# A change to a kernel

A Trainium2 kernel in raw Bass. Each change is traced through the code before it is run; then its result is given, and at the end why.

## The inputs

From the reference program:

~~~python
D_MODEL = 1024
BATCH = 1
SEQ = 512
DEPTH = 2
CHUNK = 64
N_MIXERS = 2
EPS = 1e-6
RET_HEADS = 4
RET_QK_DIM = D_MODEL // RET_HEADS
RET_V_DIM = 2 * D_MODEL // RET_HEADS
RET_QK_WIDTH = RET_HEADS * RET_QK_DIM
RET_WIDTH = RET_HEADS * RET_V_DIM
ROPE_BASE = 10000.0
ATT_HEADS = 16
ATT_HEAD_DIM = 2 * D_MODEL // ATT_HEADS
ATT_WIDTH = ATT_HEADS * ATT_HEAD_DIM
LEFT_CHUNKS = 8
BAND = (LEFT_CHUNKS + 1) * CHUNK
MAX_REL = 2 * CHUNK
N_RET_LAYERS = (DEPTH + 1) // 2
N_ATT_LAYERS = DEPTH // 2
DEPTH_2 = 1
D_MIX = 1024
GDN_HEADS = 4
GDN_HEAD_DIM = 128
GDN_WIDTH = 512
GDN_CONV = 4
GDN_CHUNK = 64
DSA_HEADS = 4
DSA_HEAD_DIM = 64
DSA_WIDTH = 256
DSA_Q_RANK = 256
DSA_KV_RANK = 128
IDX_HEADS = 4
IDX_DIM = 64
DSA_TOPK_MAX = 256
Q_BLOCK = 128
CONV_CH = 256
CONV_WIDTH = 31
MEM_LEN = 256
XA_HEADS = 4
XA_HEAD_DIM = 128
XA_WIDTH = 512
D_FF = 4 * D_MODEL
N_IN = 3 * GDN_WIDTH + GDN_WIDTH + 2 * GDN_HEADS + DSA_Q_RANK + DSA_KV_RANK + IDX_DIM + IDX_HEADS + 2 * CONV_CH
def setup_inputs(seed=0):
    out = dict(first_inputs(seed))
    for name, value in second_inputs(seed + 1).items():
        if name != "x":
            out[name + "_2"] = value
    return out
def setup_inputs(seed=0):
    import zlib
    import numpy as np
    out = dict(_drawn_inputs(seed))
    spreads = {}
    factors = {'att_q_g': 6.611,
     'att_k_g': 7.118,
     'norm_mix_2': 3.734,
     'gdn_norm_2': 8.0,
     'dsa_q_norm_2': 8.0,
     'dsa_k_norm_2': 8.0,
     'conv_dw_b_2': 6.028,
     'conv_ln_g_2': 28.724,
     'conv_ln_b_2': 22.474,
     'norm_mem_2': 8.0,
     'norm_cross_2': 8.0,
     'xa_q_norm_2': 8.0,
     'xa_k_norm_2': 8.0,
     'norm_mlp_2': 12.751}
    for name, (base, spread) in spreads.items():
        noise = np.random.default_rng([zlib.crc32(name.encode()), seed]).standard_normal(out[name].shape)
        drawn = base * np.exp(spread * noise) if base else spread * noise
        out[name] = __import__('jax').numpy.asarray(drawn.astype(out[name].dtype))
    for name, factor in factors.items():
        out[name] = (out[name] * factor).astype(out[name].dtype)
    return out
~~~

## The kernel

This version passes the check below. Parts that the changes do not touch are left out, as marked.

~~~python
from contextlib import ExitStack
import numpy as np
import concourse.bass as bass
from concourse import mybir
ALU = mybir.AluOpType
ACT = mybir.ActivationFunctionType
AX = mybir.AxisListType
F32 = mybir.dt.float32
F32R = mybir.dt.float32r
I32 = mybir.dt.int32
P = 128
D = 1024
S = 512
KT = D // P
NT = S // P
# ... lines 16 to 18 left out
RH, RQK, RV = 4, 256, 512
AH, AD = 16, 128
# ... lines 21 to 28 left out
RING = 4
# ... lines 30 to 68 left out
    def done(self, name=None):
        self.count += 1
        if name is not None:
            self.marks[name] = (self.count, self.loop)
        return self.sem, 1
# ... lines 74 to 80 left out
    def at(self, name, i=None):
        value, loop = self.known.get(name, (1, None))
        if loop is None:
            return self.sem, value
        per, start, first = self.known["loop " + loop]
        return self.sem, (i - first) * per + value
# ... lines 87 to 95 left out
def build(nc, ins, out, known):
    ctx = ExitStack()
    with ctx:
        def sb(name, shape, dt=F32, where=ctx):
            return where.enter_context(nc.sbuf_tensor(name, shape, dt))
        def sem(name):
            return ctx.enter_context(nc.semaphore(name))
# ... lines 103 to 115 left out
        hh = sb("hh", [P, KT, S], F32R)
        hl = sb("hl", [P, KT, S], F32R)
# ... lines 118 to 124 left out
        wh = sb("wh", [P, RING, KT, P], F32R)
        wl = sb("wl", [P, RING, KT, P], F32R)
# ... lines 127 to 133 left out
        acc = [ctx.enter_context(nc.psum_tensor(f"acc{b}", [P, S], F32)) for b in range(2)]
        sc = [ctx.enter_context(nc.psum_tensor(f"sc{b}", [P, S], F32)) for b in range(2)]
        ob = [ctx.enter_context(nc.psum_tensor(f"ob{b}", [P, S], F32)) for b in range(2)]
        st = ctx.enter_context(nc.psum_tensor("st", [P, S], F32))
        bc = ctx.enter_context(nc.psum_tensor("bc", [P, S], F32))
        raw_full = [sem(f"raw_full{s}") for s in range(RING)]
        high_done = sem("high_done")
        split_done = sem("split_done")
        unit_used = sem("unit_used")
# ... lines 143 to 151 left out
        PE = Steps(sem("tensor_steps"), known.get("PE", {}))
        AC = Steps(sem("scalar_steps"), known.get("AC", {}))
        V = Steps(sem("vector_steps"), known.get("V", {}))
        G = Steps(sem("gpsimd_steps"), known.get("G", {}))
        VG = Steps(sem("gate_sums"), known.get("VG", {}))
        PA = Steps(sem("ada_products"), known.get("PA", {}))
# ... lines 158 to 160 left out
        def at(name, shape, offset, dt=F32):
            size = 4
            for n in shape[1:]:
                size *= n
            assert offset + size <= REGION, (name, offset + size)
            return nc.alloc_sbuf_tensor_at(name, shape, dt, offset=region + offset)
        KB = 1024
        Yh = at("Yh", [P, 16, S], 0, F32R)
        Yl = at("Yl", [P, 16, S], 32 * KB, F32R)
        W = 64 * KB
        ada_w0 = [at(f"ada_w0{n}", [P, KT, S], n * 16 * KB) for n in range(4)]
        ADA_PART = [(1, 0), (0, 0), (1, 4), (0, 4)]
        ada_g0 = at("ada_g0", [P, KT, D], 0)
        x_tok = at("x_tok", [P, NT, D], W)
        ada_accg = at("ada_accg", [P, D], W + 39 * KB)
        ada_acc1 = at("ada_acc1", [P, 3 * D], W)
        ada_w1 = at("ada_w1", [P, 2, 3 * D], W + 12 * KB)
        q_ = at("ret_q", [P, 2, S], W)
        k_ = at("ret_k", [P, 2, S], W + 4 * KB)
# ... lines 180 to 185 stand in the diff
        sin_ = at("sin", [P, S], W + 37 * KB)
        ang = at("ang", [P, S], W + 24 * KB)
        pos = at("pos", [P, S], W + 26 * KB, I32)
        o_ = [q_[:, 0, :], q_[:, 1, :], k_[:, 0, :], k_[:, 1, :]]
        aq = at("att_q", [P, 2, S], W)
        ak = at("att_k", [P, 2, S], W + 4 * KB)
# ... lines 192 to 198 stand in the diff
        ph = at("mix_first_high", [P, KT, S], W, F32R)
        pl = at("mix_first_low", [P, KT, S], W + 16 * KB, F32R)
# ... lines 201 to 284 left out
        KOFF = [0, 512, 896, 1152]
        U = {}
# ... lines 287 to 293 left out
        def product(e, bank, u, c, rhs_high, rhs_low, start=True, stop=True, k1=KT, inputs=None, late=None, hook=None):
            s = c % RING
            e.wait_ge(split_done, u + 1)
            for k in range(k1):
                if inputs is not None:
                    e.wait_ge(*V.at(f"{inputs}h{k}"))
                if late is not None and late[0] == k:
                    e.wait_ge(*late[1])
# ... lines 302 to 305 left out
                if k == k1 - 1:
                    last.then_inc(unit_used, 1)
                if hook is not None:
                    hook(k)
        def feat(e, bank, u, c, inputs=None):
            product(e, bank, u, c, lambda k: hh[:, k, :], lambda k: hl[:, k, :], inputs=inputs)
        def pair(e, u, c, inputs=None, free=None, high=None, low=None, hooks={}):
# ... lines 313 to 316 left out
            for n, (b, k) in enumerate(order):
# ... lines 318 to 320 left out
                if k == 0:
                    e.wait_ge(split_done, u + b + 1)
# ... lines 323 to 329 left out
                if k == KT - 1:
                    last.then_inc(unit_used, 1)
        def tok(e, u, c, tag, free, lh=hh, ll=hl, tiles=NT, between=None, banks=acc):
            s = c % RING
            assert s % 2 == 0
            e.wait_ge(split_done, u + 2)
            for t in range(tiles):
                if t % 2 == 0:
                    e.wait_ge(*free[t // 2])
                o = banks[t // 2][:, (t % 2) * 256:(t % 2 + 1) * 256].rearrange("p (a n) -> p a n", a=2)
                for k in range(KT):
                    h, l = lh[:, k, t * P:(t + 1) * P], ll[:, k, t * P:(t + 1) * P]
                    e.matmul(o, h, wh[:, s:s + 2, k, :], start=(k == 0), stop=False)
                    e.matmul(o, h, wl[:, s:s + 2, k, :], start=False, stop=False)
                    last = e.matmul(o, l, wh[:, s:s + 2, k, :], start=False, stop=(k == KT - 1))
                if t == tiles - 1:
                    last.then_inc(unit_used, 2)
                elif t % 2 == 1:
                    last.then_inc(*PE.done(tag))
                if between is not None and t in between:
                    between[t]()
# ... lines 351 to 404 left out
        def norm_vector(e, tag, g, bias=None, xin=None, normed=None, hhi=None, hlo=None, n=S):
            xin, normed, hhi, hlo = (xT, hn, hh, hl) if xin is None else (xin, normed, hhi, hlo)
            e.wait_ge(*PE.at(f"{tag}bc"))
            def rest(k):
                e.wait_ge(*AC.at(f"{tag}hi{k}"))
                x, high = normed[:, k, :], hhi[:, k, :].bitcast(F32)
                if bias is None:
                    e.tensor_tensor(hlo[:, k, :], x, high, ALU.subtract).then_inc(*V.done(f"{tag}h{k}"))
                else:
                    e.scalar_tensor_tensor(out=hlo[:, k, :], in0=x, scalar=bias(k), in1=high,
                                           op0=ALU.add, op1=ALU.subtract).then_inc(*V.done(f"{tag}h{k}"))
# ... lines 416 to 431 left out
        def out_squares(e, tag, turns, tiles, before=None):
# ... lines 433 to 445 left out
        def flat_high(e, tag, name, j, g):
            e.wait_ge(*V.at(f"{name}x{j}"))
            e.activation(hh[:, j, :], xT[:, j, :], ACT.Copy, scale=sm(g, j, 1)).then_inc(*AC.done(f"{tag}hi{j}"))
        def flat_add(e, name, j):
            e.wait_ge(unit_used, U[name] + j + 1)
            bank = bc if name == "mix_out" and j == 0 else acc[j % 2]
            e.tensor_tensor(xT[:, j, :], bank[:, :], xT[:, j, :], ALU.add).then_inc(*V.done(f"{name}x{j}"))
        def flat_low(e, tag, j, g):
            e.wait_ge(*AC.at(f"{tag}hi{j}"))
            e.scalar_tensor_tensor(out=hl[:, j, :], in0=xT[:, j, :], scalar=sm(g, j, 1), in1=hh[:, j, :].bitcast(F32),
                                   op0=ALU.mult, op1=ALU.subtract).then_inc(*V.done(f"{tag}h{j}"))
        def out_tensor(e, tag, free, ready, gaps=None, between=None):
            c = U[tag]
            def turn(i):
                for half in range(2):
                    for b in range(2):
# ... lines 462 to 465 left out
                        product(e, ob[b], c + i * 4 + 2 * half + b, c + 2 * half + b,
                                lambda k: Yh[:, 8 * half + k, :], lambda k: Yl[:, 8 * half + k, :],
                                start=(half == 0), stop=(half == 1),
                                hook=None if between is None else lambda k: between(i, half, b, k))
# ... lines 470 to 478 left out
        def out_vector(e, tag, gate, between=None, sums=True):
# ... lines 480 to 482 left out
            with e.Fori(0, KT // 2) as i:
                V.enter(tag, i)
                for b in range(2):
                    x = xT[:, bass.ds(i * 2 + b, 1), :]
                    p = acc[b][:, :].unsqueeze(1)
                    e.wait_ge(unit_used, c + i * 4 + b + 3)
# ... lines 489 to 515 left out
        def _(e):
            def load(u, c, turn, src, k1=KT, n=P, col=0, k0=0):
                s = c % RING
                if c >= RING or not isinstance(turn, int):
                    e.wait_ge(split_done, u - RING + 1)
# ... lines 521 to 523 left out
            def load_ada0(n):
                part, k0 = ADA_PART[n]
                for j in range(KT // 2):
                    e.dma_start(ada_w0[n][:, 2 * j:2 * j + 2, :],
                                rows(ins["ada_w"][0], 2 * j, 2 * j + 2, part * D + k0 * P, S)).then_inc(ada_in[n][j], 16)
# ... lines 529 to 534 left out
            def load_ret(i, js):
                for j in js:
                    part, width, tile = columns_of[j]
# ... lines 538 to 591 left out
        def _(e):
            def split(s, turn, k1=KT):
                u = turn * RING + s
                e.wait_ge(raw_full[s], turn * 16 + 16)
                if not isinstance(turn, int):
                    e.wait_ge(unit_used, u - RING + 1)
                    e.sem_inc(slot_free, 1)
                e.tensor_scalar(wh[:, s, 0:k1, :], raw[:, s, 0:k1, :], 1.0, 1.0, ALU.mult, ALU.mult).then_inc(high_done, 1)
# ... lines 600 to 603 left out
                low.then_inc(split_done, 1)
# ... lines 605 to 612 left out
            def split_high(u):
                s = u % RING
                e.wait_ge(raw_full[s], u // RING * 16 + 16)
                e.wait_ge(unit_used, u - RING + 1)
                e.sem_inc(slot_free, 1)
                e.tensor_scalar(wh[:, s, :, :], raw[:, s, :, :], 1.0, 1.0, ALU.mult, ALU.mult).then_inc(high_done, 1)
            def split_low(u, half):
# ... lines 620 to 623 left out
                if half:
                    low.then_inc(split_done, 1)
# ... lines 626 to 652 left out
            e.wait_ge(unit_used, U["mix"] + len(MIX))
# ... lines 654 to 672 left out
        def _(e):
# ... lines 674 to 692 left out
            def ada_rows(n):
                e.wait_ge(*PA.at(f"rows{n}"))
                e.wait_ge(*(PA.at(f"cols{n - 2}") if n >= 2 else AC.at(f"n0ss{NT - 1}")))
                e.activation(sq[:, n % 2, :], sc[n % 2][:, :], ACT.Copy).then_inc(*AC.done(f"rows{n}"))
# ... lines 697 to 702 left out
            for k in range(KT):
# ... lines 704 to 708 left out
                e.activation(hh[:, k, :], hn[:, k, :], ACT.Identity, bias=mod[:, 0, 0, k:k + 1]).then_inc(*AC.done(f"n0hi{k}"))
            e.dma_start(dec[:, :], ins["decay"][0]).then_inc(decay_in, 16)
            e.dma_start(glev[:, :, :], ins["levels"].rearrange("p (l n) -> p l n", l=LEVELS)).then_inc(levels_in, 16)
            with e.Fori(0, RH) as i:
                AC.enter("ret_scalar", i)
                c = U["ret"] + i * 12
                e.wait_ge(*V.at("r_yl3", i - 1))
# ... lines 716 to 730 stand in the diff
                gate(0)
                gate(1)
                for n in range(4):
# ... lines 734 to 736 left out
                    e.activation((dg if n == 0 else sc[n % 2])[:, :], ob[n % 2][:, :], ACT.Square)\
# ... lines 738 to 745 left out
                e.wait_ge(*V.at("r_s3", i))
# ... lines 747 to 777 left out
            def att_evict(i, t, j):
                c = U["att"] + i * 8
                dst = (aq, ak)[j // 2][:, j % 2, :]
                e.wait_ge(unit_used, c + j + 1)
# ... lines 782 to 784 left out
                e.activation(dst, acc[j % 2][:, :], ACT.Copy,
                             scale=(qk_gain[:, 0:1] if j < 2 else 1.0)).then_inc(*AC.done(f"{t}qk{j}"))
# ... lines 787 to 794 stand in the diff
                    x = aS[:, h, QOFF[n]:QOFF[n] + (n + 1) * P]
                    r = h * 4 + n
# ... lines 797 to 802 left out
            def att_value(i, t, b):
                c = U["att"] + i * 8
# ... lines 805 to 812 stand in the diff
            e.wait_ge(*V.at("n1t0"))
            e.wait_ge(*V.at("mask"))
# ... lines 815 to 824 left out
            with e.Fori(1, AH // 2) as i:
                AC.enter("att_scalar", i, 1)
                att_evict(i, "a", 0)
                att_turned(i, "a", 0, (0, 1))
# ... lines 829 to 831 left out
                att_turned(i, "a", 0, (2, 3))
# ... lines 833 to 851 left out
            e.wait_ge(bias_in[0], 32 * (AH // 2 + 1))
            e.wait_ge(bias_in[1], 32 * (AH // 2))
# ... lines 854 to 861 left out
            def mix_high(k):
                e.wait_ge(*V.at(f"nmt{k}"))
                e.activation(hh[:, k, :], hn[:, k, :], ACT.Copy).then_inc(*AC.done(f"nmhi{k}"))
            def mix_evict(p):
                name, j = MIX[p]
                x = acc[p % 2]
                e.wait_ge(*(V.at(f"nms{p}") if p < 2 else (unit_used, U["mix"] + p + 1)))
# ... lines 869 to 1026 left out
            def dsa_probs(g, h, part):
                if g:
                    e.wait_ge(*PE.at("d_o0"))
                e.wait_ge(*PE.at(f"d_pt{g}{h}{part}"))
                a = 0
                for n in range(*TURNED[part]):
                    w_ = (NT - n) * P
                    e.activation(dP[:, h, KOFF[n]:KOFF[n] + w_], bc[:, a:a + w_], ACT.Copy)\
                     .then_inc(*AC.done(f"d_ptc{g}{h}{part}"))
# ... lines 1036 to 1074 left out
            for t in range(NT):
                e.wait_ge(*PE.at(f"g_vn{t}"))
                e.activation(gvn[:, t % 2, :, :], heads(sc[t % 2]), ACT.Copy).then_inc(*AC.done(f"g_vnc{t}"))
# ... lines 1078 to 1112 left out
            for h in range(XH):
                e.wait_ge(unit_used, U["xa_k"] + 1 + h)
# ... lines 1115 to 1117 left out
            def cross_values(j):
                e.wait_ge(unit_used, U["xa_v"] + 2 + 2 * j)
# ... lines 1120 to 1123 left out
            def cross_query(h):
                e.wait_ge(unit_used, U["xa_q"] + 1 + h)
# ... lines 1126 to 1165 left out
            for half in range(2):
                if half:
                    e.wait_ge(*PE.at("nfbc"))
                    e.activation(fscale[:, :], bc[:, :], ACT.Copy).then_inc(*AC.done("nfscale"))
                    e.wait_ge(unit_used, U["mlp_out0"] + 16)
                with e.Fori(0, 4) as i:
                    AC.enter(f"mlp{half}_scalar", i)
                    for j in range(4):
                        b = j % 2
                        e.wait_ge(unit_used, U[f"mlp_in{half}"] + j + 1 + i * 4)
# ... lines 1176 to 1186 left out
        def _(e):
# ... lines 1188 to 1210 left out
            def ada_turned(n):
                part, k0 = ADA_PART[n]
# ... lines 1213 to 1220 left out
            def first_unit(j, k0, k1):
                u = U["ret"] + j
                bank = (acc[0], acc[1], ob[0], ob[1])[j]
                e.wait_ge(split_done, u + 1)
                for k in range(k0, k1):
                    e.wait_ge(*V.at(f"n0h{k}"))
                    e.matmul(bank[:, :], wh[:, u % RING, k, :], hh[:, k, :], start=(k == 0), stop=False)
                    e.matmul(bank[:, :], wh[:, u % RING, k, :], hl[:, k, :], start=False, stop=False)
                    last = e.matmul(bank[:, :], wl[:, u % RING, k, :], hh[:, k, :], start=False, stop=(k == KT - 1))
                if k1 == KT:
                    last.then_inc(unit_used, 1)
# ... lines 1232 to 1244 left out
            ada_turned(3)
            first_unit(2, 0, 4)
# ... lines 1247 to 1252 stand in the diff
                    pair(e, c, U["ret"], None, [V.at(f"r_g{j + 2}", i - 1) for j in range(2)])
# ... lines 1254 to 1261 stand in the diff
                        e.wait_ge(*V.at(f"r_s{n - 2}", i))
                    for d in range(2):
                        last = e.matmul(sc[n % 2][:, 0:(NT - n) * P], k_[:, d, n * P:(n + 1) * P],
# ... lines 1265 to 1279 stand in the diff
                e.wait_ge(*V.at("r_ss3", i))
                turned_squares(e, dg, st, "r_cols3")
                e.wait_ge(*V.at("r_g1", i))
                feat(e, acc[1], c + 11, U["ret"] + 11)
# ... lines 1284 to 1319 left out
            for n in range(16, 24):
                last = e.matmul(sc[0][:, n:n + 1], ada_acc1[:, n * P:(n + 1) * P], ones[:, 0:1], start=True, stop=True)
            last.then_inc(*PE.done("ada1gate"))
            norm_spread(e, "n1")
            def att_scores(i, t, h, n):
# ... lines 1325 to 1331 left out
                e.matmul(sc[n % 2][:, 0:(n + 1) * P], aq[:, h, n * P:(n + 1) * P], ak[:, h, 0:(n + 1) * P],
                         start=True, stop=True).then_inc(*PE.done(f"{t}sc{h}{n}"))
            def att_turned(i, t, h, n):
                r = h * NT + n
# ... lines 1336 to 1344 stand in the diff
                last.then_inc(*PE.done(f"{t}pt{h}{n}"))
# ... lines 1346 to 1354 stand in the diff
                if n >= 2:
                    e.wait_ge(*V.at(f"{t}sum{n - 2}", i))
                turned_squares(e, sq[:, n % 2, :], (st, bc)[n % 2], f"{t}cols{n}")
            def att_qk(i, t, free, inputs=None):
# ... lines 1359 to 1367 left out
                for j in range(4):
# ... lines 1369 to 1372 left out
                    if t == "a":
# ... lines 1374 to 1381 left out
                        if j == 2:
                            att_values(i, t, 0)
                            att_turned(i, t, 1, 0)
                            att_turned(i, t, 1, 1)
                        if j == 3:
                            att_turned(i, t, 1, 2)
                            att_turned(i, t, 1, 3)
            def att_vg(i, t):
# ... lines 1390 to 1392 left out
                def values_and_spread():
                    if t == "a":
                        att_values(i, t, 1)
                    e.wait_ge(*V.at(f"{t}root", i))
                    spread(e, f"{t}bc0", c0=8)
                tok(e, c + 4, U["att"] + 4, f"{t}v", [AC.at(f"{t}qk2", i), AC.at(f"{t}qk3", i)],
                    between={0: last_sums, 1: values_and_spread})
                e.wait_ge(*V.at(f"{t}k0", i))
# ... lines 1401 to 1411 stand in the diff
            att_qk(0, "p", lambda j: V.at(f"ret_outx{KT - 1}"), "n1")
            att_vg(0, "p")
            with e.Fori(1, AH // 2) as i:
# ... lines 1415 to 1417 left out
                PE.leave(AH // 2 - 1)
            def last_scores():
                att_scores(AH // 2, "z", 1, 2)
# ... lines 1421 to 1433 stand in the diff
                    for b in range(2):
                        if half == 0:
                            e.wait_ge(*(V.at(f"att_outx{n + b - 2}") if n else V.at(f"ag{b}", AH // 2 - 1)))
                        if n == 0 and b == 0:
                            e.wait_ge(*ready[half])
# ... lines 1439 to 1447 stand in the diff
                e.wait_ge(*AC.at(f"att_outsq{KT - 1}"))
                columns(e, sq[:, 1, :], 0, False, "last", f"nmcols{KT - 1}")
# ... lines 1450 to 1563 left out
            for p in range(len(MIX)):
# ... lines 1565 to 1570 left out
                if p >= 4:
# ... lines 1572 to 1576 left out
                    product(e, acc[p % 2], u, u, lambda k: hh[:, k, :], lambda k: hl[:, k, :],
                            hook=second_index if p == 11 else None)
# ... lines 1579 to 1624 left out
            def dsa_scores(g, h, part):
                r0 = h * DD
                i = g * 2 + h
                if part:
                    e.wait_ge(*V.at(f"d_s{i}{part - 1}"))
# ... lines 1630 to 1636 left out
                last.then_inc(*PE.done(f"d_sc{i}{part}"))
            def dsa_transposes(g, h, part):
                e.wait_ge(*V.at(f"d_norm{g}{h}"))
                if part or h:
                    e.wait_ge(*AC.at(f"d_ptc{g}{h}{part - 1}" if part else f"d_ptc{g}02"))
# ... lines 1642 to 1648 left out
                last.then_inc(*PE.done(f"d_pt{g}{h}{part}"))
# ... lines 1650 to 1751 left out
            def mix_out_part(j, ks):
                u = U["mix_out"] + j
                for k in ks:
                    if k == 4:
                        e.wait_ge(split_done, u + 1)
# ... lines 1757 to 1762 left out
                    if k == 3:
                        last.then_inc(unit_used, 1)
# ... lines 1765 to 1815 left out
            def out_flat(name, ready, k1, between=None, late=None):
                e.wait_ge(*ready)
                for j in range(KT):
                    if name == "mix_out" and j < 3:
                        mix_out_part(j, range(4))
                    else:
                        bank = acc[j % 2] if name != "mix_out" else mix_bank[j]
                        if j >= 2:
                            e.wait_ge(*V.at(f"{name}x{j - 2}"))
                        product(e, bank, U[name] + j, U[name] + j, lambda k: Mh[:, k, :], lambda k: Ml[:, k, :], k1=k1,
                                late=late if j == 0 else None)
# ... lines 1827 to 1833 left out
            for h in range(XH):
                u = U["xa_k"] + h
                e.wait_ge(*AC.at(f"m{KT - 2 + h}" if h < 2 else f"x_k{h - 2}"))
                e.wait_ge(split_done, u + 1)
# ... lines 1838 to 1844 left out
                last.then_inc(unit_used, 1)
# ... lines 1846 to 1944 left out
        def _(e):
# ... lines 1946 to 1979 left out
            def ada_mod(n):
                part, k0 = ADA_PART[n]
# ... lines 1982 to 2014 left out
            with e.Fori(0, RH) as i:
                V.enter("ret_vector", i)
                c = U["ret"] + i * 12
                for a, x in ((0, q_), (2, k_)):
                    e.wait_ge(*AC.at(f"r_qk{a + 1}", i))
# ... lines 2020 to 2022 left out
                    step(e, e.tensor_tensor(t2, x2, sin_[:, :], ALU.mult), V)
                    e.tensor_tensor(x1, x1, cos_[:, :], ALU.mult).then_inc(*V.done())
# ... lines 2025 to 2035 stand in the diff
                                           op0=ALU.add, op1=ALU.mult).then_inc(*V.done(f"r_g{n}"))
                gate(0)
                gate(1)
                for n in range(1, 4):
                    e.wait_ge(*AC.at(f"r_sq{n}", i))
                    step(e, e.tensor_tensor(dg[:, :], dg[:, :], sc[n % 2][:, :], ALU.add), V, f"r_ss{n}")
                e.wait_ge(*PE.at("r_cols3", i))
                step(e, e.tensor_reduce(rs[:, 1, 0:NT], st[:, :].rearrange("p (t n) -> p t n", t=NT), AX.X, ALU.add), V)
                step(e, e.tensor_scalar(rs[:, 1, 0:NT], rs[:, 1, 0:NT], 1.0 / RV, EPS, ALU.mult, ALU.add), V)
# ... lines 2045 to 2048 left out
                def rest(n):
                    e.wait_ge(*AC.at(f"r_yh{n}", i))
                    e.tensor_tensor(Yl[:, bass.ds(i * 4 + n, 1), :], o_[n].unsqueeze(1),
                                    Yh[:, bass.ds(i * 4 + n, 1), :].bitcast(F32), ALU.subtract)\
# ... lines 2053 to 2072 left out
            def ret_out_add(n):
                e.wait_ge(unit_used, U["ret_out"] + n // 2 * 4 + n % 2 + 3)
# ... lines 2075 to 2110 left out
            def att_scores(i, t, h, n):
                x = aS[:, h, QOFF[n]:QOFF[n] + (n + 1) * P]
                r = h * 4 + n
                e.wait_ge(*PE.at(f"{t}sc{h}{n}", i))
# ... lines 2115 to 2129 left out
            def att_out_value(i, t, h):
                e.wait_ge(*PE.at(f"{t}o{h}", i))
                e.scalar_tensor_tensor(out=ay[:, h, :], in0=sc[h][:, :], scalar=0.5, in1=ag[:, h, :],
                                       op0=ALU.mult, op1=ALU.mult).then_inc(*V.done(f"{t}y{h}"))
            def att_low(pair, i, t, h):
                e.wait_ge(*AC.at(f"{t}yh{h}", i))
# ... lines 2136 to 2145 stand in the diff
                e.tensor_reduce(rs[:, 1, 4 * n:4 * n + 4], (st, bc)[n % 2][:, :].rearrange("p (t n) -> p t n", t=NT),
                                AX.X, ALU.add).then_inc(*V.done(f"{t}sum{n}"))
            def att_roots(i, t):
                e.wait_ge(*V.last())
                step(e, e.tensor_scalar(rs[:, 1, 0:16], rs[:, 1, 0:16], 1.0 / AD, EPS, ALU.mult, ALU.add), V)
                roots(e, 0, 16, f"{t}root")
                step(e, e.tensor_scalar(rs[:, 0, 0:8], rs[:, 0, 0:8], AD ** -0.5, None, ALU.mult), V)
# ... lines 2153 to 2158 left out
                                       op0=ALU.add, op1=ALU.mult).then_inc(*V.done(f"{t}g{h}"))
            def att_second(i, t):
# ... lines 2161 to 2166 stand in the diff
                att_normalize(i, t, 0)
                att_gate(i, t, 1)
# ... lines 2169 to 2175 left out
            att_second(0, "p")
            with e.Fori(1, AH // 2) as i:
# ... lines 2178 to 2187 stand in the diff
                att_key(i, "a", 0)
                att_low(i - 1, i, "a", 1)
# ... lines 2190 to 2198 stand in the diff
                                       op0=ALU.mult, op1=ALU.add).then_inc(*V.done(f"att_outx{n}"))
            def att_out_sum(n):
# ... lines 2201 to 2206 left out
            def first_low(n):
                e.wait_ge(*AC.at(f"nphi{n}"))
                e.scalar_tensor_tensor(out=pl[:, n, :], in0=xT[:, n, :], scalar=sm("norm_mix", n, 1),
                                       in1=ph[:, n, :].bitcast(F32), op0=ALU.mult, op1=ALU.subtract).then_inc(*V.done(f"nph{n}"))
# ... lines 2211 to 2221 left out
            def mix_low(k):
                e.wait_ge(*AC.at(f"nmhi{k}"))
                e.tensor_tensor(hl[:, k, :], hn[:, k, :], hh[:, k, :].bitcast(F32), ALU.subtract).then_inc(*V.done(f"nmh{k}"))
            def mix_scaled(p):
                e.wait_ge(*V.at("nmscale"))
                e.wait_ge(unit_used, U["mix"] + p + 1)
# ... lines 2228 to 2251 left out
            def conv_tap(j, k):
                w_ = small[:, cw + j * CONVW + CONVW - 1 - k:cw + j * CONVW + CONVW - k]
                if k == 0:
                    e.wait_ge(*V.at(f"c_in{j}"))
                    e.tensor_scalar(co[:, j, :], sc[j][:, :], w_, None, ALU.mult).then_inc(*V.done(f"c_{k}{j}"))
# ... lines 2257 to 2321 left out
            def bank(x):
# ... lines 2323 to 2339 left out
            def centre():
                e.wait_ge(*PE.at("c_mbc"))
                for j in range(2):
                    e.tensor_tensor(co[:, j, :], co[:, j, :], bc[:, :], ALU.subtract).then_inc(*V.done(f"c_centered{j}"))
# ... lines 2344 to 2427 left out
            e.wait_ge(unit_used, U["mix"] + len(MIX))
            for t in (2, 3, 0, 1):
                gdn_rows(t, "g_kq", sc + ob, gQKT, "g_QKT")
            def dsa_scores(g, h, part):
                i = g * 2 + h
                e.wait_ge(*PE.at(f"d_sc{i}{part}"))
                if g:
                    e.wait_ge(*PE.at(f"d_pt0{h}{(1, 2, 2)[part]}"))
                a = 0
                for n in range(*SCORES[part]):
# ... lines 2438 to 2441 left out
                    e.scalar_tensor_tensor(out=x, in0=st[:, a:a + w_], scalar=dsc[:, col:col + 1], in1=m,
                                           op0=ALU.mult, op1=ALU.add).then_inc(*V.done(f"d_s{i}{part}"))
# ... lines 2444 to 2517 left out
            def scaled(t):
                e.wait_ge(*PE.at(f"g_obc{t}"))
                e.scalar_tensor_tensor(out=goz[:, t, :, :], in0=goz[:, t, :, :], scalar=gc[:, 14, 0:1],
                                       in1=bank(sc[t % 2]), op0=ALU.mult, op1=ALU.mult).then_inc(*V.done(f"g_y{t}"))
            def low(t):
                e.wait_ge(*AC.at(f"g_hi{t}"))
                e.tensor_tensor(Ml[:, 0:GH, t * P:(t + 1) * P], goz[:, t, :, :],
                                Mh[:, 0:GH, t * P:(t + 1) * P].bitcast(F32), ALU.subtract).then_inc(*V.done(f"g_lo{t}"))
            for t in range(NT - 1):
                e.wait_ge(*PE.at(f"g_U{t}"))
                if t == 0:
                    e.tensor_copy(gst[0][:, :, :], bank(acc[0])).then_inc(*V.done("g_S0"))
# ... lines 2530 to 2739 left out
~~~

## The check

Each version is built for the chip and then run in the instruction-level simulator with its race detector on. The run must end, and the outputs must be finite and agree with the reference within bounds. A version can fail by a data race, a semaphore race, a deadlock, NaN or inf, wrong values, a read of memory that it has not written, or a refusal by the build. The simulator fills memory that was never written with NaN and refuses most reads of bytes that still belong to an earlier tile.

## Change 1, to the kernel above

~~~diff
--- before.py
+++ after.py
@@ -180,6 +180,10 @@
         v_ = at("ret_v", [P, NT, RV], W + 8 * KB)
         s_ = at("ret_gate", [P, 4, S], W + 16 * KB)
         t_ = at("ret_scores", [P, 10 * P], W + 24 * KB)
+        vh_ = at("ret_v_high", [P, NT - 1, RV], W + 8 * KB, F32R)
+        vl_ = at("ret_v_low", [P, NT - 1, RV], 24 * KB, F32R)
+        th_ = at("ret_scores_high", [P, 9 * P], 56 * KB, F32R)
+        tl_ = at("ret_scores_low", [P, 9 * P], W + 24 * KB, F32R)
         tmp = at("ret_tmp", [P, 2, S], W + 29 * KB)
         dec = at("ret_decay", [P, S], W + 33 * KB)
         cos_ = at("cos", [P, S], W + 35 * KB)
@@ -192,7 +196,11 @@
         av = at("att_v", [P, NT, 2 * AD], W + 8 * KB)
         ag = at("att_gate", [P, 2, S], W + 12 * KB)
         aS = at("att_scores", [P, 2, 10 * P], W + 16 * KB)
-        aP = at("att_probs_t", [P, 2, 10 * P], W + 26 * KB)
+        avh = at("att_v_high", [P, NT - 1, 2 * AD], W + 8 * KB, F32R)
+        avl = Yl[:, 14:16, :].rearrange("p h (t n) -> p h t n", t=NT)
+        aP = at("att_probs_t", [P, 10 * P], W + 26 * KB)
+        aPh = at("att_probs_high", [P, 9 * P], W + 26 * KB, F32R)
+        aPl = at("att_probs_low", [P, 9 * P], W + 31 * KB, F32R)
         ab = at("att_bias", [P, 2, S], W + 36 * KB)
         ay = at("att_y", [P, 2, S], W + 40 * KB)
         amax = sb("amax", [P, 3, 16])
@@ -716,15 +724,17 @@
                 for j, dst in enumerate((q_[:, 0, :], q_[:, 1, :], k_[:, 0, :], k_[:, 1, :])):
                     e.wait_ge(unit_used, c + j + 1)
                     e.activation(dst, (acc + ob)[j][:, :], ACT.Copy).then_inc(*AC.done(f"r_qk{j}"))
-                for n in range(2):
-                    for b in range(2):
-                        if b == 0:
-                            e.wait_ge(*PE.at(f"r_v{n}", i))
-                        else:
-                            e.wait_ge(unit_used, c + 6 + 2 * n)
-                        e.activation(v_[:, 2 * b:2 * b + 2, n * 256:(n + 1) * 256],
-                                     acc[b][:, :].rearrange("p (t n) -> p t n", t=2), ACT.Copy)\
-                         .then_inc(*AC.done(f"r_v{n}{b}"))
+                for t in (2, 3, 0, 1):
+                    if t % 2 == 0:
+                        e.wait_ge(*PE.at(f"r_v{t}", i))
+                    else:
+                        e.wait_ge(unit_used, c + 6 if t == 3 else c + 8)
+                    e.activation((v_ if t == 3 else vh_)[:, t, :], (acc + ob)[t][:, :], ACT.Copy)\
+                     .then_inc(*AC.done(f"r_v{t}"))
+                for n in range(3):
+                    part = slice(KOFF[n], KOFF[n] + (NT - n) * P)
+                    e.wait_ge(*V.at(f"r_s{n}", i))
+                    e.activation(th_[:, part], t_[:, part], ACT.Copy).then_inc(*AC.done(f"r_th_{n}"))
                 def gate(n):
                     e.wait_ge(unit_used, c + 9 + n)
                     e.activation(s_[:, n, :], acc[n % 2][:, :], ACT.Tanh, scale=0.5).then_inc(*AC.done(f"r_th{n}"))
@@ -787,8 +797,8 @@
             def att_turned(i, t, h, ns):
                 for n in ns:
                     e.wait_ge(*PE.at(f"{t}pt{h}{n}", i))
-                    e.activation(aP[:, h, KOFF[n]:KOFF[n] + (NT - n) * P], ob[n % 2][:, 0:(NT - n) * P],
-                                 ACT.Copy).then_inc(*AC.done(f"{t}pt{h}{n}"))
+                    e.activation((aP if n == NT - 1 else aPh)[:, KOFF[n]:KOFF[n] + (NT - n) * P],
+                                 ob[n % 2][:, 0:(NT - n) * P], ACT.Copy).then_inc(*AC.done(f"{t}pt{h}{n}"))
             def att_exp(i, t, h):
                 e.wait_ge(*V.at(f"{t}nm{h}", i))
                 for n in range(NT):
@@ -805,8 +815,12 @@
                 e.wait_ge(*(PE.at(f"{t}v", i) if b == 0 else (unit_used, c + 6)))
                 if t == "a" and b == 0:
                     e.wait_ge(*PE.at("ao1", i))
-                e.activation(av[:, 2 * b:2 * b + 2, :], acc[b][:, :].rearrange("p (t n) -> p t n", t=2),
-                             ACT.Copy).then_inc(*AC.done(f"{t}v{b}"))
+                if b == 0:
+                    e.activation(avh[:, 0:2, :], acc[0][:, :].rearrange("p (t n) -> p t n", t=2),
+                                 ACT.Copy).then_inc(*AC.done(f"{t}v0"))
+                else:
+                    e.activation(avh[:, 2, :], acc[1][:, 0:256], ACT.Copy).then_inc(*AC.done(f"{t}v2"))
+                    e.activation(av[:, 3, :], acc[1][:, 256:512], ACT.Copy).then_inc(*AC.done(f"{t}v1"))
             def att_gate(i, t, h):
                 e.wait_ge(unit_used, U["att"] + i * 8 + 7 + h)
                 e.activation(ag[:, h, :], acc[h][:, :], ACT.Tanh, scale=0.5).then_inc(*AC.done(f"{t}th{h}"))
@@ -1247,6 +1261,27 @@
             for j in range(3):
                 first_unit(j, 4, KT)
             first_unit(3, 0, KT)
+            def ret_values(i, u, c):
+                s0 = c % RING
+                def tile(t, bank, a, n):
+                    for k in range(KT):
+                        s, o = s0 + a, bank[:, a * P:(a + n) * P].rearrange("p (a n) -> p a n", a=n)
+                        h, l = hh[:, k, t * P:(t + 1) * P], hl[:, k, t * P:(t + 1) * P]
+                        e.matmul(o, h, wh[:, s:s + n, k, :], start=(k == 0), stop=False)
+                        e.matmul(o, h, wl[:, s:s + n, k, :], start=False, stop=False)
+                        last = e.matmul(o, l, wh[:, s:s + n, k, :], start=False, stop=(k == KT - 1))
+                    return last
+                e.wait_ge(split_done, u + 2)
+                for t in range(2):
+                    e.wait_ge(*AC.at(f"r_qk{t}", i))
+                    tile(t, acc[t], 0, 2)
+                e.wait_ge(split_done, u + 4)
+                e.wait_ge(*AC.at("r_qk2", i))
+                tile(2, ob[0], 0, 4).then_inc(*PE.done("r_v2"))
+                e.wait_ge(*AC.at("r_qk3", i))
+                tile(3, ob[1], 0, 4).then_inc(unit_used, 2)
+                tile(0, acc[0], 2, 2).then_inc(*PE.done("r_v0"))
+                tile(1, acc[1], 2, 2).then_inc(unit_used, 2)
             def ret_head(i):
                 c = U["ret"] + i * 12
                 if not isinstance(i, int):
@@ -1254,8 +1289,7 @@
                     for j in range(2, 4):
                         e.wait_ge(*AC.at(f"r_oc{j}", i - 1))
                         feat(e, ob[j % 2], c + j, U["ret"] + j)
-                tok(e, c + 4, U["ret"] + 4, "r_v0", [AC.at("r_qk0", i), AC.at("r_qk1", i)])
-                tok(e, c + 6, U["ret"] + 6, "r_v1", [AC.at("r_v00", i), AC.at("r_v01", i)])
+                ret_values(i, c + 4, U["ret"] + 4)
                 e.wait_ge(*V.at("r_rope3", i))
                 for n in range(NT):
                     if n >= 2:
@@ -1265,15 +1299,19 @@
                                         q_[:, d, n * P:S], start=(d == 0), stop=(d == 1))
                     last.then_inc(*PE.done(f"r_sc{n}"))
                 for n in range(2):
-                    e.wait_ge(*AC.at(f"r_v1{n}", i))
+                    e.wait_ge(*V.at(f"r_vl{n}", i))
                     feat(e, acc[n], c + 8 + n, U["ret"] + 8 + n)
-                e.wait_ge(*V.at("r_s3", i))
+                e.wait_ge(*V.at("r_tl2", i))
                 for n in range(4):
                     if n >= 2:
                         e.wait_ge(*AC.at(f"r_oc{n - 2}", i))
-                    for t in range(NT):
-                        last = e.matmul(ob[n % 2][:, t * P:S], v_[:, t, n * P:(n + 1) * P],
-                                        t_[:, KOFF[t]:KOFF[t] + (NT - t) * P], start=(t == 0), stop=(t == NT - 1))
+                    for t in range(NT - 1):
+                        o, part = ob[n % 2][:, t * P:S], slice(KOFF[t], KOFF[t] + (NT - t) * P)
+                        e.matmul(o, vh_[:, t, n * P:(n + 1) * P], th_[:, part], start=(t == 0), stop=False)
+                        e.matmul(o, vh_[:, t, n * P:(n + 1) * P], tl_[:, part], start=False, stop=False)
+                        e.matmul(o, vl_[:, t, n * P:(n + 1) * P], th_[:, part], start=False, stop=False)
+                    last = e.matmul(ob[n % 2][:, (NT - 1) * P:S], v_[:, NT - 1, n * P:(n + 1) * P],
+                                    t_[:, KOFF[NT - 1]:KOFF[NT - 1] + P], start=False, stop=True)
                     last.then_inc(*PE.done(f"r_o{n}"))
                 e.wait_ge(*V.at("r_g0", i))
                 feat(e, acc[0], c + 10, U["ret"] + 10)
@@ -1336,9 +1374,9 @@
                 if n == 0:
                     e.wait_ge(*(V.at(f"{t}norm1", i) if h else V.at("anorm0", i - 1)))
                 if r >= 2:
-                    e.wait_ge(*AC.at(f"{t}pt{(r - 2) // NT}{(r - 2) % NT}", i))
+                    e.wait_ge(*(AC.at(f"{t}pt03", i) if r == 5 else V.at(f"{t}pl{(r - 2) // NT}{(r - 2) % NT}", i)))
                 else:
-                    e.wait_ge(*AC.at(f"apt1{n + 2}", i - 1))
+                    e.wait_ge(*(AC.at("apt13", i - 1) if n else V.at("apl12", i - 1)))
                 for m in range(n, NT):
                     last = e.transpose(ob[n % 2][:, (m - n) * P:(m - n + 1) * P],
                                        aS[:, h, QOFF[m] + n * P:QOFF[m] + (n + 1) * P], ident)
@@ -1346,9 +1384,14 @@
             def att_values(i, t, h):
                 e.wait_ge(*V.at(f"{t}s1{h + 2}", i))
                 e.wait_ge(*AC.at(f"{t}pt{h}3", i))
-                for n in range(NT):
-                    last = e.matmul(sc[h][:, n * P:S], av[:, n, h * P:(h + 1) * P],
-                                    aP[:, h, KOFF[n]:KOFF[n] + (NT - n) * P], start=(n == 0), stop=(n == NT - 1))
+                e.wait_ge(*V.at(f"{t}pl{h}2", i))
+                for n in range(NT - 1):
+                    o, part = sc[h][:, n * P:S], slice(KOFF[n], KOFF[n] + (NT - n) * P)
+                    e.matmul(o, avh[:, n, h * P:(h + 1) * P], aPh[:, part], start=(n == 0), stop=False)
+                    e.matmul(o, avh[:, n, h * P:(h + 1) * P], aPl[:, part], start=False, stop=False)
+                    e.matmul(o, avl[:, h, n, :], aPh[:, part], start=False, stop=False)
+                last = e.matmul(sc[h][:, (NT - 1) * P:S], av[:, NT - 1, h * P:(h + 1) * P],
+                                aP[:, KOFF[NT - 1]:KOFF[NT - 1] + P], start=False, stop=True)
                 last.then_inc(*PE.done(f"{t}o{h}"))
             def att_squares(i, t, n):
                 e.wait_ge(*AC.at(f"{t}sq{n}", i))
@@ -1401,11 +1444,12 @@
                 spread(e, f"{t}bc1", c0=12)
                 att_scores(i, t, 0, 0)
                 att_scores(i, t, 0, 1)
-                e.wait_ge(*AC.at(f"{t}v0", i))
+                e.wait_ge(*V.at(f"{t}vl0", i))
                 feat(e, acc[0], c + 6, U["att"] + 6)
                 att_scores(i, t, 0, 2)
                 att_scores(i, t, 0, 3)
                 e.wait_ge(*AC.at(f"{t}v1", i))
+                e.wait_ge(*V.at(f"{t}vl1", i))
                 feat(e, acc[1], c + 7, U["att"] + 7)
                 att_scores(i, t, 1, 0)
                 att_scores(i, t, 1, 1)
@@ -1421,13 +1465,20 @@
                 att_scores(AH // 2, "z", 1, 3)
                 att_turned(AH // 2, "z", 0, 0)
                 att_turned(AH // 2, "z", 0, 1)
-            def last_values():
-                att_turned(AH // 2, "z", 0, 2)
-                att_turned(AH // 2, "z", 0, 3)
-                att_values(AH // 2, "z", 0)
-                for n in range(NT):
-                    att_turned(AH // 2, "z", 1, n)
-                att_values(AH // 2, "z", 1)
+            def last_turned(k):
+                if k == 1:
+                    att_turned(AH // 2, "z", 0, 2)
+                    att_turned(AH // 2, "z", 0, 3)
+                if k == 4:
+                    att_values(AH // 2, "z", 0)
+                    att_turned(AH // 2, "z", 1, 0)
+                    att_turned(AH // 2, "z", 1, 1)
+                if k == 7:
+                    att_turned(AH // 2, "z", 1, 2)
+                    att_turned(AH // 2, "z", 1, 3)
+            def last_values(k):
+                if k == 1:
+                    att_values(AH // 2, "z", 1)
             ready = [V.at("ayl1", AH // 4), V.at("ayl1", AH // 4 + 2)]
             for n in range(0, KT, 2):
                 for half in range(2):
@@ -1439,9 +1490,10 @@
                         u = U["att_out"] + 2 * n + 2 * half + b
                         product(e, acc[b], u, u, lambda k: Yh[:, 8 * half + k, :], lambda k: Yl[:, 8 * half + k, :],
                                 start=(half == 0), stop=(half == 1),
-                                late=(6, V.at("zyl1")) if n == 0 and half == 1 and b == 0 else None)
-                        if n == 0 and half == 0:
-                            (last_scores, last_values)[b]()
+                                late=(6, V.at("zyl1")) if n == 0 and half == 1 and b == 0 else None,
+                                hook={(0, 1): last_turned, (1, 0): last_values}.get((half, b)) if n == 0 else None)
+                        if n == 0 and half == 0 and b == 0:
+                            last_scores()
             def mix_squares():
                 e.wait_ge(*V.at(f"att_outss{KT - 2}"))
                 columns(e, dg, 0, "first", False)
@@ -2025,11 +2077,20 @@
                     step(e, e.tensor_tensor(x2, x2, cos_[:, :], ALU.mult), V)
                     e.tensor_tensor(x1, x1, t2, ALU.subtract).then_inc(*V.done(f"r_rope{a}"))
                     step(e, e.tensor_tensor(x2, x2, t1, ALU.add), V, f"r_rope{a + 1}")
+                for t in (2, 0, 1):
+                    e.wait_ge(*AC.at(f"r_v{t}", i))
+                    e.tensor_tensor(vl_[:, t, :], (acc + ob)[t][:, :], vh_[:, t, :].bitcast(F32), ALU.subtract)\
+                     .then_inc(*V.done(f"r_vl{t}"))
                 e.wait_ge(decay_in, i * 16 + 16)
                 for n in range(NT):
                     e.wait_ge(*PE.at(f"r_sc{n}", i))
                     e.tensor_tensor(t_[:, KOFF[n]:KOFF[n] + (NT - n) * P], sc[n % 2][:, 0:(NT - n) * P],
                                     dec[:, 0:(NT - n) * P], ALU.mult).then_inc(*V.done(f"r_s{n}"))
+                for n in range(3):
+                    part = slice(KOFF[n], KOFF[n] + (NT - n) * P)
+                    e.wait_ge(*AC.at(f"r_th_{n}", i))
+                    e.tensor_tensor(tl_[:, part], t_[:, part], th_[:, part].bitcast(F32), ALU.subtract)\
+                     .then_inc(*V.done(f"r_tl{n}"))
                 def gate(n):
                     e.wait_ge(*AC.at(f"r_th{n}", i))
                     e.scalar_tensor_tensor(out=s_[:, n, :], in0=s_[:, n, :], scalar=1.0, in1=acc[n % 2][:, :],
@@ -2136,10 +2197,24 @@
                 e.tensor_tensor(Yl[:, bass.ds(pair * 2 + h, 1), :], ay[:, h, :].unsqueeze(1),
                                 Yh[:, bass.ds(pair * 2 + h, 1), :].bitcast(F32), ALU.subtract)\
                  .then_inc(*V.done(f"{t}yl{h}"))
+            def att_probs_low(i, t, h, n):
+                part = slice(KOFF[n], KOFF[n] + (NT - n) * P)
+                e.wait_ge(*AC.at(f"{t}pt{h}{n}", i))
+                e.tensor_tensor(aPl[:, part], ob[n % 2][:, 0:(NT - n) * P], aPh[:, part].bitcast(F32), ALU.subtract)\
+                 .then_inc(*V.done(f"{t}pl{h}{n}"))
+            def att_value_low(i, t, b):
+                tiles = slice(2 * b, 2 + b)
+                e.wait_ge(*AC.at(f"{t}v{b}", i))
+                e.tensor_tensor(avl[:, :, tiles, :].rearrange("p h t n -> p t h n"),
+                                acc[b][:, 0:(512, 256)[b]].rearrange("p (t h n) -> p t h n", h=2, n=AD),
+                                avh[:, tiles, :].bitcast(F32).rearrange("p t (h n) -> p t h n", h=2), ALU.subtract)\
+                 .then_inc(*V.done(f"{t}vl{b}"))
             def att_first(i, t):
                 for n in (2, 3):
                     att_scores(i, t, 1, n)
                 att_maxima(t, 1)
+                att_probs_low(i, t, 0, 0)
+                att_probs_low(i, t, 0, 1)
                 att_normalize(i, t, 1)
             def att_sum(i, t, n):
                 e.wait_ge(*PE.at(f"{t}cols{n}", i))
@@ -2161,6 +2236,8 @@
                 att_key(i, t, 1)
                 e.wait_ge(bias_in[0], i * 32 + 32)
                 for n in range(NT):
+                    if n % 2 == 0:
+                        att_value_low(i, t, n // 2)
                     att_scores(i, t, 0, n)
                 att_maxima(t, 0)
                 att_gate(i, t, 0)
@@ -2178,10 +2255,14 @@
                 V.enter("att_vector", i, 1)
                 att_first(i, "a")
                 att_sum(i, "a", 0)
+                att_probs_low(i, "a", 0, 2)
                 att_sum(i, "a", 1)
                 att_out_value(i, "a", 0)
+                att_probs_low(i, "a", 1, 0)
+                att_probs_low(i, "a", 1, 1)
+                att_low(i - 1, i, "a", 0)
                 att_sum(i, "a", 2)
-                att_low(i - 1, i, "a", 0)
+                att_probs_low(i, "a", 1, 2)
                 att_sum(i, "a", 3)
                 att_roots(i, "a")
                 att_out_value(i, "a", 1)
@@ -2190,9 +2271,14 @@
                 att_second(i, "a")
                 V.leave(AH // 2 - 1)
             att_first(0, "z")
-            for h in range(2):
-                att_out_value(0, "z", h)
-                att_low(AH // 2 - 1, 0, "z", h)
+            att_probs_low(0, "z", 0, 2)
+            att_out_value(0, "z", 0)
+            att_probs_low(0, "z", 1, 0)
+            att_probs_low(0, "z", 1, 1)
+            att_low(AH // 2 - 1, 0, "z", 0)
+            att_probs_low(0, "z", 1, 2)
+            att_out_value(0, "z", 1)
+            att_low(AH // 2 - 1, 0, "z", 1)
             def att_out_add(n):
                 e.wait_ge(unit_used, U["att_out"] + n // 2 * 4 + n % 2 + 3)
                 e.scalar_tensor_tensor(out=xT[:, n, :], in0=acc[n % 2][:, :], scalar=mod[:, 1, 2, n:n + 1], in1=xT[:, n, :],
~~~

### Trace

1. Hunks in order.
- 180: adds `vh_` (W+8 KiB, over `v_`), `vl_` (24 KiB), `th_` (56 KiB), `tl_` (over `t_`), all F32R.
- 192: `avh` over `av`; `avl` = `Yl[:, 14:16]`; `aP` loses its head axis; `aPh` over `aP`; `aPl` at W+31 KiB.
- 716: ACT evicts values by token tile from `acc+ob` (marks `r_v{t}`), writes `th_` (`r_th_{n}`).
- 787, 805: ACT writes `aPh`/`aP`, `avh`/`av`; new mark `{t}v2`.
- 1247, 1254: `ret_values` replaces two `tok` calls; banks `acc[0..1]`, `ob[0..1]`.
- 1265: three-term output product; waits `r_vl{n}`, `r_tl2`.
- 1336, 1346, 1401: new waits `pl`, `vl0`, `vl1`; three-term `att_values`.
- 1421, 1439: last pair moves into product hooks.
- 2025: V writes `vl_`, `tl_`.
- 2136 to 2190: `att_probs_low`, `att_value_low`, reordered calls.

2. Aliases in bytes. `vl_` is 3×512×4 = 6144 B at 24–30 KiB, inside `Yh[12:15]`. `th_` is 4608 B at 56–60.5 KiB, inside `Yl[12:15]`. Only head 3 writes those rows, after `r_o`, and that follows the last read of `vl_` and `th_`. `aPh` spans W+26 to W+30.5, `aP` ends at W+31, `aPl` ends at W+35.5, below `ab` at W+36. KOFF[2]+256 = 1152 = 9P, so each slice fits. The n=3 block stays at columns 1152–1280 of `aP` and `t_`, beyond the F32R views.

3. `unit_used` count. The old code gave 2+2; the new code gives 2 at tile 3 and 2 at tile 1. ACT waits c+6 for t=3 and c+8 for t=1, which matches. c = U["ret"]+4; `tile(2, ob[0], 0, 4)` slices `wh[:, s0:s0+4]`, which needs s0=0. `tok` asserted only evenness. `att`/`ret` unit bases are set in lines left out. The early +2 at tile 3 frees slots s0, s0+1; later tiles use a=2, slots s0+2 and s0+3, so the split cannot overwrite a live slot.

4. Accumulation flags in `ret_values`. Order on `acc[0]`: tile(0,a=0) writes columns 0–255, start at k=0, finished at k=7. Later tile(0,a=2) starts on columns 256–511. The Trainium skill, "PSUM — Partial Sum Buffer", states that a first matmul clears the written-bits of the bank, not the data. Columns 0–255 are complete and get no more adds, so they survive. Four-slot outputs are 512 columns, one bank.

5. Banks against ACT. `acc[t]` waits `r_qk{t}`, `ob[0]` waits `r_qk2`, `ob[1]` waits `r_qk3`; each eviction precedes the overwrite. ACT reads `acc[0]` after PE `r_v0`, `acc[1]` after c+8; PE has then left both. V reads `(acc+ob)[t]` after AC `r_v{t}`. `feat` into `acc[n]` waits `r_vl{n}`. `ob[0]` is rewritten after `r_tl2`, a later V count than `r_vl2`. Does anything cover ACT's t=3 eviction of `ob[1]` and `v_[:, 3]`? `r_tl2` waits AC `r_th_2`, a later count of the same ACT semaphore than `r_v3`, so it does.

6. The replaced wait `V.at("r_s3")` becomes `r_tl2`. V issues `r_s0..3`, then `r_tl0..2`, so the count of `r_tl2` exceeds that of `r_s3` and covers the read of `t_[1152:1280]`. `tl_` overwrites `t_` in place after `r_th_{n}`, when ACT's read is done. Next head: V writes `t_` after PE `r_sc{n}`, a PE count after the earlier `r_o3`. ACT writes `th_` after `r_s{n}`, and `vh_` after PE `r_v2`, likewise later. V writes each tile of `vl_` after ACT's write of that tile of `vh_` (AC `r_v{t}`). For head 0, `vl_` and `th_` overlay `ada_w0`/`ada_g0`; the last readers of `ada_g0` lie in lines left out.

7. Cycle in retention? V: rope, then `r_vl` (needs PE `ret_values`, which needs only AC `r_qk`), then `r_s{n}` (PE scores need `r_rope3`, `r_s{n-2}`), then `r_tl` (ACT `r_th_` needs `r_s`). ACT gate waits c+9 from `feat`, which needs `r_vl0`. Every wait points backwards.

8. `att_value_low`, b=1: `e.wait_ge(*AC.at(f"{t}v{b}"))` is `v1`, the second activation, after `v2` in count, so `avh[:, 2]` is written and ACT has left `acc[1]`. tiles = slice(2,3), source `acc[1][:, 0:256]`: shapes agree. For b=0, slice(0,2), 512 columns. `feat` into `acc[b]` waits `vl{b}`. The overwrite of `avl` follows AC `v0`, which waits PE `ao1` for "a"; the last `att_values` read has ended.

9. `avl` against `Yl[14:16]`. `att_low(AH//2-1, ..., "z", 0)` writes `Yl[14]` = `avl[:,0]` after `zyh0`, which follows `zo0`, the last read of head 0's half. `Yl[15]` follows `zo1`. For "p", `avl` overwrites retention output rows after PE `pv`, later than the `ret_out` products on PE. Products reading `Yl[14]` (half 1, k=6) wait `zyl1`.

10. Shared `aP` between heads. ACT writes head 1's block after PE `pt1{n}`. On PE `att_values(i,t,0)` comes before `att_turned(i,t,1,0)` at j==2, so `o0` is an earlier PE count. Head 0 of the next trip: `att_values(…,1)` runs in `att_vg` of the previous trip, before the next `pt00`. V's `aPl` write follows AC `pt`. In `last_turned`, k==4 keeps the same order.

11. `ob` reuse. r=2 waits `pl00`, r=3 `pl01`, r=4 `pl02`, r=5 AC `pt03`, r=6 `pl10`, r=7 `pl11`; r=0 waits `apl12` and r=1 `apt13` of trip i-1. Each is the last reader of that bank. `att_values` waits `pl{h}2`, the latest low of that head, and earlier `vl1` was waited in `att_vg`.

12. Cycle in attention? V: `pl00`, `pl01` (need PE `pt00`, `pt01`, AC copies), then `norm1`, `sum0`, `pl02`, `sum1`, `y0` (needs `o0`), `pl10`, `pl11`, `yl0`, `sum2`, `pl12`, `sum3`. PE: `pt02` needs `pl00`; j==2 `att_values(0)` needs `pl02`, which stands behind `sum0`, needing PE `cols0`. j==3 `pt12` needs `pl10`, behind `sum1` and so `cols1`. PE `cols2` needs `sum0`, `cols3` needs `sum1`. The cycle closes only if `cols0` is issued after j==2 or `cols1` after j==3. In the old order `y0` also stood behind `sum1`. Placement of `att_squares`, and ACT's order of `pt1x` against `yh0` and squares, are in lines left out.

13. `att_second`: `vl0` precedes `s00`. PE issues `tok` before `sc00`, ACT `v0` waits PE `v` and `ao1`, both inside `tok`. `vl1` needs c+6, also `tok`. PE `feat` waits `vl0` after `sc01`; V reaches it first. No loop arises in printed lines.

14. Hooks. Transposes use `ob`, values use `sc`, the open product uses `acc[b]`; no bank is shared. `att_values(z,1)` is at k==1 of half 1, b 0, before the k==6 wait on `zyl1`, which it feeds. V's "z" chain has no wait on `att_out` units before `zyl1`.

15. Operands. V reads one PSUM input each; outputs are SBUF. F32R is written by ACT Copy and V subtract; both matmul operands are F32R in the three-term products and F32 in the last. On mixing the two dtypes in one accumulation group the Trainium skill does not say.

16. Weighing. No printed line yields a certain fault. Open points: ordering in omitted attention lines (deadlock), head 0's overlay of `ada_g0`, builder checks on mixed dtypes. The riskiest new access is the shared `aP`/`aPh` written for head 1, closed by `e.wait_ge(*PE.at(f"{t}pt{h}{n}", i))` standing after `o0`. The forecast is a pass.

Verdict before the run: it passes the check (chance of passing: 66 in 100).

### Result

The version passed the check. It also gave the right result on a Trainium2 chip.

## Why change 1 passed

A near version failed with a data race:

~~~text
PsumBankConflict: PSUM bank conflict (core 0): DVE READ(acc1) and the earlier Activation READ(acc1) both use PSUM bank 1, partitions 0-31, and nothing orders them: the earlier instruction is Activation instruction #183 and engine DVE is only synchronized with Activation instructions through #182.
Prior Instruction I-1819 : ACT Activation out=[dt.float32@att_v_83_set+768:[[1024, 128], [1, 256]]] in=[dt.float32@acc1_set+256:[[512, 128], [1, 256]], 0, 1, 0] func=ActivationFunctionType.Copy  update:S[scalar_steps]++1
[cut]
~~~

From that version to this one:

~~~diff
--- before.py
+++ after.py
@@ -2205,5 +2205,5 @@
             def att_value_low(i, t, b):
                 tiles = slice(2 * b, 2 + b)
-                e.wait_ge(*AC.at(f"{t}v{2 * b}", i))
+                e.wait_ge(*AC.at(f"{t}v{b}", i))
                 e.tensor_tensor(avl[:, :, tiles, :].rearrange("p h t n -> p t h n"),
                                 acc[b][:, 0:(512, 256)[b]].rearrange("p (t h n) -> p t h n", h=2, n=AD),
~~~

The tightest spot is the handover of `acc[1]` from ACT to VectorE in the attention values. The change splits ACT's eviction for b=1 into two activations: `acc[1][:, 0:256]` into `avh[:, 2, :]` (mark `v2`), then `acc[1][:, 256:512]` into `av[:, 3, :]` (mark `v1`). `att_value_low` then reads `acc[1][:, 0:256]` on VectorE. Its wait `e.wait_ge(*AC.at(f"{t}v{b}", i))` names `v1` for b=1, the later activation, so ACT has left the bank.

The near version waits on `v{2 * b}`: the same `v0` for b=0, but `v2` for b=1. That covers the data VectorE needs, yet leaves the second activation in flight. The message agrees: DVE is synchronized with Activation through #182, and the unordered one is #183, I-1819, which reads `acc1` at offset 256 and writes `att_v` at offset 768 = 3 × 256, that is `av[:, 3, :]`.

The deciding rule is in the Trainium skill, "PSUM — Partial Sum Buffer": two engines on one bank and quadrant at once collide, read against read and at disjoint columns included, and colliding readers mostly get wrong data. The message applies the same rule. The near version on a chip: not run. The passing version was right on a chip.

The trace in hindsight. Step 8 decided it: it read the b=1 wait as `v1`, the second activation, and concluded that ACT had left `acc[1]`; the near version fails exactly there. Two steps slip in a detail without changing the outcome: step 7 says `ret_values` needs only AC `r_qk`, but it also waits on `split_done` (`u + 2`, `u + 4`); step 15 gives each VectorE instruction one PSUM input, but the subtract into `tl_` reads only SBUF. Steps 3 (unit bases for `s0=0`), 6 (readers of `ada_g0`), 12 (placement of `att_squares`, ACT's order) and step 2's claim on who writes `Yh[12:15]` rested on left-out lines. The pass settles those doubts for the build and the simulator: no deadlock, no race on the overlay. Step 15's doubt on F32R and F32 matmuls in one accumulation group is settled by the build and the chip result.

To carry over. When one engine's eviction of a PSUM bank is split into several instructions and another engine then reads that bank, check that the second engine waits on the last of them, not only on the one that produces its data, even for two reads at disjoint columns.
